# A change to a kernel

A Trainium2 kernel in raw Bass for eight cores. Each change is traced through the code before it is run; then its result is given, and at the end why.

## The inputs

From the reference program:

~~~python
D_MODEL = 1024
BATCH = 1
SEQ = 512
DEPTH = 1
MEM_LEN = 256
MIX_W = D_MODEL // 2
N_BRANCH = 4
CONV_W = MIX_W
CONV_K = 31
DN_HEADS = 4
DN_HEAD_DIM = MIX_W // DN_HEADS
DN_CONV_K = 4
DN_CHUNK = 64
GM_W = MIX_W
GM_GROUPS = 4
GM_CHUNK = 128
POOL_W = MIX_W
POOL_WINDOWS = (2, 4, 8, 16)
POOL_GROUPS = len(POOL_WINDOWS)
XA_HEADS = 4
XA_HEAD_DIM = D_MODEL // XA_HEADS
FFN_W = 4 * D_MODEL
IN_W = 2 * CONV_W + 4 * MIX_W + 2 * DN_HEADS + 2 * GM_W + POOL_W + N_BRANCH * D_MODEL
kernel_name = 'hybrid_gated_conv_deltanet_gmlp_pool_trunk'
_drawn_inputs = setup_inputs
def setup_inputs(seed: int = 0) -> dict:
    key = jax.random.key(seed)
    ks = jax.random.split(key, 40)
    f32 = jnp.float32
    L, D = DEPTH, D_MODEL
    nrm = lambda i, shape, scale: jax.random.normal(ks[i], shape, f32) * scale
    gain = lambda i, shape: 1.0 + 0.1 * jax.random.normal(ks[i], shape, f32)
    dt = jnp.exp(jax.random.uniform(ks[10], (L, DN_HEADS), f32) * (np.log(0.1) - np.log(0.001))
                 + np.log(0.001))
    return {
        'x': nrm(0, (BATCH, SEQ, D), 1.0),
        'mem': nrm(1, (BATCH, MEM_LEN, D), 1.0),
        'norm_mix': gain(2, (L, D)),
        'w_in': nrm(3, (L, D, IN_W), D ** -0.5),
        'conv_a_w': nrm(4, (L, CONV_K, CONV_W), CONV_K ** -0.5),
        'conv_a_b': nrm(5, (L, CONV_W), 0.02),
        'ln_a_g': gain(6, (L, CONV_W)),
        'ln_a_b': nrm(7, (L, CONV_W), 0.02),
        'dn_conv_w': nrm(8, (L, DN_CONV_K, 3 * MIX_W), DN_CONV_K ** -0.5),
        'dn_a_log': jnp.log(jax.random.uniform(ks[9], (L, DN_HEADS), f32, 1.0, 16.0)),
        'dn_dt_bias': dt + jnp.log(-jnp.expm1(-dt)),
        'dn_norm_g': gain(11, (L, DN_HEAD_DIM)),
        'gm_ln_g': gain(12, (L, GM_W)),
        'gm_ln_b': nrm(13, (L, GM_W), 0.02),
        'gm_ws': nrm(14, (L, GM_GROUPS, GM_CHUNK, GM_CHUNK), GM_CHUNK ** -0.5),
        'gm_bs': gain(15, (L, GM_GROUPS, GM_CHUNK)),
        'pool_w': nrm(16, (L, POOL_GROUPS, POOL_W // POOL_GROUPS, POOL_W // POOL_GROUPS),
                      (POOL_W // POOL_GROUPS) ** -0.5),
        'pool_scale': gain(17, (L, POOL_W)),
        'w_branch': nrm(18, (L, N_BRANCH, MIX_W, D), MIX_W ** -0.5),
        'w_out': nrm(19, (L, D, D), D ** -0.5),
        'norm_xa': gain(20, (L, D)),
        'norm_mem': gain(21, (L, D)),
        'xa_wq': nrm(22, (L, D, D), D ** -0.5),
        'xa_wkv': nrm(23, (L, D, 2 * D), D ** -0.5),
        'xa_wo': nrm(24, (L, D, D), D ** -0.5),
        'norm_mlp': gain(25, (L, D)),
        'mlp_w1': nrm(26, (L, D, FFN_W), D ** -0.5),
        'mlp_w2': nrm(27, (L, FFN_W, D), FFN_W ** -0.5),
        'norm_f': gain(28, (D,)),
    }
def setup_inputs(seed=0):
    import zlib
    import numpy as np
    out = dict(_drawn_inputs(seed))
    spreads = {}
    factors = {'conv_a_b': 4.802,
     'ln_a_b': 8.0,
     'gm_ln_g': 2.718,
     'gm_ln_b': 8.0,
     'norm_xa': 6.385,
     'norm_mem': 4.121}
    for name, (base, spread) in spreads.items():
        noise = np.random.default_rng([zlib.crc32(name.encode()), seed]).standard_normal(out[name].shape)
        drawn = base * np.exp(spread * noise) if base else spread * noise
        out[name] = __import__('jax').numpy.asarray(drawn.astype(out[name].dtype))
    for name, factor in factors.items():
        out[name] = (out[name] * factor).astype(out[name].dtype)
    return out
~~~

## The kernel

This version passes the check below. Parts that the changes do not touch are left out, as marked.

~~~python
from contextlib import ExitStack
import numpy as np
import concourse.bass as bass
from concourse import mybir
NCORES = 8
P = 128
D = 1024
SEQ = 512
T = 512
OWN = SEQ // NCORES
MEM = 256
KT = D // P
NC = T // P
MIX = D // 2
# ... lines 15 to 17 left out
FFN = 4 * D
HIST = 32
HALF = 512
# ... lines 21 to 26 left out
RING = 11
SLABS = [("kv", 8), ("conv", 8), ("pool_vg", 8), ("q", 4), ("u_dgate", 8), ("gate_p", 8), ("gate_c", 8),
         ("gate_a", 8), ("proj_p", 4), ("proj_c", 4), ("gate_o", 8), ("proj_a", 4), ("proj_o", 4),
         ("out", 8), ("xq", 8), ("xk", 8), ("xv", 8), ("xo", 8), ("w1", 32), ("w2", 32)]
FIRST = {}
_at = 0
for _name, _n in SLABS:
    FIRST[_name] = _at
    _at += _n
NU = _at // 2
def end(name, slabs=None):
    return (FIRST[name] + (dict(SLABS)[name] if slabs is None else slabs)) // 2
LENT = [(RING - 1 + end("kv"), RING - 1 + end("kv")),
        (RING + end("kv"), end("gate_o") - 1),
        (RING + 1 + end("pool_vg"), end("xk", 4) - 1),
        (RING + 2 + end("gate_c", 4), None),
        (RING + 3 + end("gate_c", 6), None),
        (RING + 3 + end("proj_c", 2), None),
        (RING + 4 + end("gate_o", 2), None), (RING + 5 + end("gate_o", 2), None),
        (RING + 5 + end("proj_a"), None), (RING + 6 + end("proj_a"), None),
        (RING + 7 + end("proj_a"), None)]
PLACES = RING + len(LENT)
PLACE = []
_order, _filled, _last = list(range(RING)), [0] * PLACES, [None] * PLACES
for _u in range(NU):
    _new = [RING + n for n, (first, _) in enumerate(LENT) if first == _u]
    if _new:
        _order = _new + _order
    while _order[0] >= RING and LENT[_order[0] - RING][1] is not None and _u > LENT[_order[0] - RING][1]:
        _order.pop(0)
    _p = _order.pop(0)
    _order.append(_p)
    PLACE.append((_p, _filled[_p], _last[_p]))
    _filled[_p], _last[_p] = _filled[_p] + 1, _u
# ... lines 61 to 66 stand in the diff
for _names in ("ms_mm rstd_mm bd_mm bd_t gam_mm", "pool_sum_mm pool_w_mm mix_mm qsum_mm attn_mm",
               "a_t q_t c_t a_back a_norm_t o_t"):
    for _n, _name in enumerate(_names.split()):
        NTH[_name] = _n + 1
PIECES = {name: 2 * n for n, name in enumerate("merged norm_xa xq attn norm_mlp".split())}
GATE_BANK = (0, 1, 0, 0)
PROJ_BANK = (1, 0, 1, 1)
COLS = {}
_at = 0
for _name, _n in [("norm_mix", 8), ("norm_mem", 8), ("norm_xa", 8), ("norm_mlp", 8), ("conv_w", 4 * TAPS), ("conv_b", 4),
                  ("ln_a_g", 4), ("ln_a_b", 4), ("dn_w", 48), ("pool_s", 4), ("eps6", 1), ("eps5", 1),
                  ("gm_bias", 4), ("wbd", 8 * KT)]:
    COLS[_name] = _at
    _at += _n
NCOLS = _at
ROWS = {}
_at = 0
for _name, _n in [("a_log", 4), ("dt_bias", 4), ("gm_g", MIX), ("gm_b", MIX), ("dn_g", P)]:
    ROWS[_name] = _at
    _at += _n
NROWS = _at
CONST = {}
_at = 0
for _name, _n in [("ident", P), ("tri", P), ("mask", P), ("causal", OWN), ("parity", 2),
                  ("pool", 8 * OWN), ("fold", P)]:
    CONST[_name] = _at
    _at += _n
NCONST = _at
def trunk(nc, wall, x_t, x_own, mem_d, cols_d, rows_d, const_d, ws_d, pool_w_d, norm_f_d, out):
    with ExitStack() as ctx:
        def sb(name, shape):
            return ctx.enter_context(nc.sbuf_tensor(name, shape, F32))
        def sem(name):
            return ctx.enter_context(nc.semaphore(name))
        ring = sb("ring", [P, RING, 2 * D])
# ... lines 102 to 109 left out
        resid, norm_f = rows[:, 8:8 + HALF], rows[:, 8 + HALF:8 + D]
        wbd, bd_rows = sb("wbd", [P, KT, 8]), sb("bd_rows", [P, P])
        with ExitStack() as early:
            split = lambda name, shape: early.enter_context(nc.sbuf_tensor(name, shape, F32R))
            x_hi, x_lo = split("x_hi", [P, KT, T]), split("x_lo", [P, KT, T])
            w_hi, w_lo = split("w_hi", [P, SPLITS, D]), split("w_lo", [P, SPLITS, D])
        mem_buf = sb("mem_buf", [P, 2, 2 * D])
        sig = sb("sig", [P, 5, HALF])
        merged = sb("merged", [P, HALF])
        branch_t = sb("branch_t", [P, 4, MT, OWN])
        lhs = sb("lhs", [P, 2, HALF])
# ... lines 121 to 136 left out
        late_ring = sb("late_ring", [P, 3, 2 * D])
        places = ([ring[:, n, :] for n in range(RING)] + [buf[:, 3, :], mem_buf[:, 1, :], buf[:, 0, :], buf[:, 6, :], buf[:, 4, :]]
                  + [buf[:, n, :] for n in (2, 5, 3)] + [late_ring[:, n, :] for n in range(3)])
        ps = ctx.enter_context(nc.psum_tensor("ps", [P, 8, HALF], F32))
# ... lines 141 to 144 left out
        ident, tri, mask, fold = (const[:, CONST[n]:CONST[n] + P] for n in ("ident", "tri", "mask", "fold"))
# ... lines 146 to 160 left out
        def piece(ap, i):
            return ap[:, i * 2 * P:(i + 1) * 2 * P]
# ... lines 163 to 168 left out
            return [(slice(at, at + n), slice(at + n, at + 2 * n)) for at in range(0, P, 2 * n)]
        k_z, v_feat = feats(0), feats(0)
        k_feat = feats(1)
        k_dec = mats(2)
        y_m = mats(3)
        v_z = feats(5)
        x_c, y_c = (buf[:, 4, n * HALF:(n + 1) * HALF].rearrange("p (h c t) -> p h c t", h=HEADS, c=NC) for n in range(2))
        solved = buf[:, 4, HALF:D].rearrange("p (r k) -> p r k", k=16)
        prod, solved_t = buf[:, 4, D:D + HALF], buf[:, 4, D + HALF:2 * D]
        x_q64 = buf[0:64, 4, D:2 * D].rearrange("p (h c t) -> p h c t", h=HEADS, c=NC)
        v_tok = mats(5)
        a_m = mats(6)
        xin = buf[:, 5:7, :].rearrange("p a (k t) -> p (a k) t", t=T)
        x_sq = buf[:, 2:4, :].rearrange("p a (k t) -> p (a k) t", t=T)
        mem = mem_buf[:, 0, :].rearrange("p (m d) -> p m d", m=2)
        mem_t = mem_buf[:, 1, :].rearrange("p (k m) -> p k m", k=KT)
        qk, qk_t = (buf[:, k, :].rearrange("p (g d) -> p g d", g=2) for k in (0, 1))
        pm, pm_t = qk, qk_t
        probs, probs_t, attn_out, attn_out_t = (sig[:, n, :] for n in range(4))
        x_q, x_q_t = (h_last[:, 4 * n:4 * n + 4, :].rearrange("p k t -> p (k t)") for n in range(2))
        hidden = buf[:, 1, :].rearrange("p (n c) -> p n c", n=4)
        hidden_t = buf[:, 0, :].rearrange("p (n c) -> p n c", n=4)
        junk, mem_junk = rstd, sig[:, 2:4, :].rearrange("p n t -> p (n t)")
        a_gate, silu_gate, u_gelu = sig[:, 4, :], merged, merged
        beta, g_col, gam, egl, egam = (small[:, n, :] for n in range(5))
        k_r, k_std, b_r, b_r2, kbe, kd = (small[:, n, :] for n in range(5, 11))
        s_exp, s_abs = small[:, 11, :], small[:, 12, :]
        q_std, o_sum, o_std, stat = (small[:, n, :] for n in range(13, 17))
        tok_rstd = small[:, 16, 8:8 + NC]
# ... lines 198 to 204 stand in the diff
        names = ("piece_t branch_tr branch_mm small_mm w_hi w_lo x_hi x_lo wbd_ready res_ready res_sq res_sum "
                 "res_root r_ready h_lhs pair_act pair_dve pair_tr pair_t_act pair_t_dve ln_var ln_root "
                 "cols_in const_in rows_in late_in mem_in out_sent x_squared sq_sum ms_root ms_ready h_gain ones_ready h_ready kv_taken "
                 "k_conv v_conv k_silu k_sq v_silu bd_rows g_step bd_act rows_mm dec_pre "
                 "dec_ready dec_exp pool_made k_root k_t k_dec gram_mm a_ready a_diag solved x0 v_t v_tok lv_t "
                 "lv_masked lv_p lv_y x_q64_t x_q64 a2_sig a_tok a_feat a_norm a_branch kv_even z_copied "
                 "p_ready vg_gelu vn_ready c_ready c_feat q_conv q_silu q_sq qsum q_root attn_ready "
                 "u_gelu dg_silu sig_ready proj_taken ks_mm rhs_ready u_mm u_ready s_mm s_ready o_mm o_sq "
                 "o_root q_dec o_ready o_feat memsq mem_root mem_ready mem_tt mem_t merged_ready lhs_ready "
                 "xq_ready xq_feat score_mm neg_max exp_done probs_ready probs_tr probs_t pm_mm ao_mm ao_ready "
                 "ao_feat_act ao_feat_dve relu sq_ready hid_tr hid_feat y_out y_out_act").split()
        s = {n: sem(n) for n in names}
        block = ctx.enter_context(nc.Block())
        @block.sync
# ... lines 219 to 225 stand in the diff
            lent_free = [(s["sq_sum"], 1), (unit_done, end("kv")), (s["v_t"], HEADS), (s["lv_t"], 2 * HEADS),
                         (s["lv_p"], 2 * HEADS), (s["s_mm"], 2 * (NC - 1)),
                         (s["u_mm"], 2 * NC), (s["u_mm"], 2 * NC)] + [(s["branch_tr"], NTH["o_t"])] * 3
            for u in range(1, NU):
                place, _, before = PLACE[u]
                if before is not None:
# ... lines 232 to 241 stand in the diff
            sp.wait_ge(s["y_out"], 1)
            sp.dma_start(piece(out, 0), piece(merged, 0)).then_inc(s["out_sent"], 16)
            sp.wait_ge(s["out_sent"], 32)
        @block.tensor
        def _(pe):
            t = nc.tensor
            def tile_of(name, k):
                n = FIRST[name] + k
                return places[PLACE[n // 2][0]][:, n % 2 * D:n % 2 * D + D]
# ... lines 251 to 259 stand in the diff
                if (FIRST[name] + k) % 2:
                    ins.then_inc(unit_done, 1)
            def transposes(bank, src, n, width=P, at=0, part=slice(0, P)):
                for j in range(n):
                    last = t.transpose(ps[0:P, bank, at + j * width:at + (j + 1) * width], src[part, j * P:(j + 1) * P],
                                       ident[part, part])
                return last
            def halves(bank, left, w, first, last):
                for e in range(2):
                    ins = t.matmul(ps[e * 64:e * 64 + 64, bank, :], left, w[:, e * HALF:(e + 1) * HALF], start=first,
                                   stop=last)
                return ins
            def product(name, bank, left, count=KT, skip=0, kts=None, pieces=None):
                for k in range(count) if kts is None else kts:
                    if pieces and k in (0, 2):
                        pe.wait_ge(pieces[0], pieces[1] + k // 2 + 1)
                    w = slab(name, skip + k)
                    ins = halves(bank, left(k), w, k == 0, k == count - 1)
                    used(name, skip + k, ins)
            own = lambda k: h_last[:, k, OWN:P]
            def gate(b, name, kts):
                if kts[0] == 0:
                    if b == 0:
                        pe.wait_ge(s["z_copied"], 4)
                    elif b == 1:
                        pe.wait_ge(s["u_gelu"], 1)
                        pe.wait_ge(s["dg_silu"], 1)
                    elif b == 2:
                        pe.wait_ge(s["sig_ready"], 1)
# ... lines 289 to 300 left out
            def low(n):
# ... lines 302 to 305 left out
                ins.then_inc(unit_done if n % 2 else s["kv_even"], 1)
# ... lines 307 to 329 left out
            for c in range(NC):
                ins = t.matmul(ps[:, 6, c * P:(c + 1) * P], tok_rstd[:, c:c + 1].to_broadcast([P, P]), ident, start=True,
# ... lines 332 to 335 left out
            for k in range(KT):
                for c in range(NC):
                    ins = t.matmul(ps[32 * c:32 * c + 8, 4, 0:P], wbd[:, k, :], xin[:, k, c * P:(c + 1) * P],
# ... lines 339 to 343 left out
            t.transpose(ps[:, 5, 0:P], bd_rows[:, :], ident).then_inc(s["small_mm"], 1)
# ... lines 345 to 369 left out
            def conv(batch):
                for k in batch:
                    own_rows(slab("conv", k), k, 0, both=2)
# ... lines 373 to 389 left out
            def pool_vg(batch):
                for k in batch:
                    own_rows(slab("pool_vg", k)[:, 0:HALF], k, 2)
                for k in batch:
                    t.matmul(ps[:, 3, :], h_last[:, k, :], tile_of("pool_vg", k)[:, HALF:D], start=k == 0, stop=k == KT - 1)
                if batch[0] == 0:
                    pe.wait_ge(s["a_tok"], 1)
                for k in batch:
                    used("pool_vg", k, hist_rows(tile_of("pool_vg", k)[:, 0:HALF], k, 1))
            def with_history(bank, src):
                for j in range(2):
                    t.transpose(own_part(ps[:, bank, :], j), src[:, j * P:(j + 1) * P], ident)
                return t.transpose(hist_part(ps[:, bank, :]), src[:, 2 * P:3 * P], ident)
# ... lines 403 to 413 left out
            def q_own():
                pe.wait_ge(s["a_feat"], 1)
                for k in range(4):
                    w = slab("q", k)
                    for e in range(2):
                        own_rows(w[:, e * HALF:(e + 1) * HALF], 2 * k + e, 0)
            def q_history():
                pe.wait_ge(s["z_copied"], 2)
                for k in range(4):
                    for e in range(2):
                        ins = hist_rows(tile_of("q", k)[:, e * HALF:(e + 1) * HALF], 2 * k + e, 1)
# ... lines 425 to 466 left out
            def a_tokens():
                pe.wait_ge(pool_step, 2 * TAPS)
                pe.wait_ge(s["c_feat"], 1)
                for f in range(4):
                    ins = t.transpose(ps[0:64, 3, f * P:(f + 1) * P], a_conv[:, f, :], ident)
# ... lines 472 to 478 left out
            def level_products(lv, n):
                for h in range(HEADS):
# ... lines 481 to 483 left out
                    for c in range(NC):
                        for first, second in halves_of(n):
                            right = y_m[second, h, c, second] if lv else y_c[second, h, c, :]
                            ins = t.matmul(ps[first, 4 + h, c * n:(c + 1) * n], a_m[second, h, c, first], right, start=True, stop=True)
                    ins.then_inc(s["lv_t"], 1)
            def level_corrections(lv, n):
                for h in range(HEADS):
                    pe.wait_ge(s["lv_masked"], lv * 4 + h + 1)
                    for c in range(NC):
                        for first, _ in halves_of(n):
                            left_side = x_q64[first, h, c, :] if lv else x_c[first, h, c, :]
                            ins = t.matmul(ps[first, 4 + h, 256 + c * n:256 + (c + 1) * n], left_side, level_t[first, h, c, 0:n],
                                           start=True, stop=True)
                    ins.then_inc(s["lv_p"], 1)
            def quarters_back():
                pe.wait_ge(s["x_q64"], 4)
                for h in range(HEADS):
                    pe.wait_ge(s["lv_y"], h + 1)
                    for c in range(NC):
                        ins = t.transpose(ps[0:64, 4 + h, c * 64:(c + 1) * 64], y_m[0:64, h, c, 0:64], ident[0:64, 0:64])
# ... lines 504 to 541 left out
            def new_values(c):
                for h in range(HEADS):
                    if c == 0:
                        pe.wait_ge(s["lv_y"], 4 + (h + 1 if h < 2 else HEADS))
                    elif h % 2 == 0:
# ... lines 547 to 594 left out
            def mem_features(mt):
                pe.wait_ge(s["mem_ready"], mt + 1)
                for k in range(KT):
                    ins = t.transpose(ps[:, 4 + 2 * mt + k // 4, k % 4 * P:(k % 4 + 1) * P], mem[:, mt, k * P:(k + 1) * P],
                                      ident)
# ... lines 600 to 603 left out
            def features(src, made, before):
                for i in range(2):
                    pe.wait_ge(made, before + i + 1)
                    transposes(PIECE_BANK[i], piece(src, i), 2).then_inc(s["piece_t"], 1)
# ... lines 608 to 611 left out
            features(resid, s["res_ready"], 0)
            product("xq", 0, left(1), kts=range(4), pieces=(s["h_lhs"], 0))
            pe.wait_ge(s["res_sq"], 1)
            t.matmul(ps[:, 3, 0:1], fold, norm[:, 0:1], start=True, stop=True).then_inc(s["res_sum"], 1)
# ... lines 616 to 619 left out
            for g in range(2):
                for d in range(2):
                    w = (slab("xk", g * 4 + d * 2), slab("xk", g * 4 + d * 2 + 1))
                    for f in range(2):
                        for e in range(2):
                            at = (2 * e + d) * P + g * OWN
                            ins = t.matmul(ps[e * 64:e * 64 + 64, 4 + 2 * g + f, :], x_q_t[:, at:at + OWN],
                                           w[e][:, f * HALF:(f + 1) * HALF], start=d == 0, stop=d == 1)
                    used("xk", g * 4 + d * 2 + 1, ins)
            def pair_features(g, bank, src, before):
                pe.wait_ge(s["pair_act"], before + g + 1)
                transposes(bank, src[:, g, 0:HALF], 4).then_inc(s["pair_tr"], 1)
                pe.wait_ge(s["pair_dve"], before + g + 1)
                transposes(bank + 1, src[:, g, HALF:D], 4).then_inc(s["pair_tr"], 1)
# ... lines 634 to 648 left out
            for g in range(2):
                pe.wait_ge(s["probs_t"], g + 1)
                for f in range(2):
                    for mt in range(2):
                        ins = t.matmul(ps[:, 2 * g + f, :], probs_t[:, g * MEM + mt * P:g * MEM + (mt + 1) * P],
                                       mem[:, mt, f * HALF:(f + 1) * HALF], start=mt == 0, stop=mt == 1)
# ... lines 655 to 659 left out
            for quarter, pieces in enumerate((s["pair_t_act"], s["pair_t_dve"])):
                for g in range(2):
                    pe.wait_ge(pieces, 3 + g)
                    for k in range(4 * quarter, 4 * quarter + 4):
                        w = slab("xv", k)
# ... lines 665 to 667 left out
                                           pm_t[:, g, k * P + e * OWN:k * P + (e + 1) * OWN],
                                           w[:, h * 256:(h + 1) * 256], start=k == 0, stop=k == KT - 1)
                        if g:
                            used("xv", k, ins)
                        elif k == KT - 1:
                            ins.then_inc(s["ao_mm"], 1)
            features(attn_out, s["ao_ready"], 0)
            def attn_left(k):
                h, j = k // 2, k % 2
                at = (h // 2 * 2 + j) * P + h % 2 * OWN
                return attn_out_t[:, at:at + OWN]
            for i in range(2):
                pe.wait_ge((s["ao_feat_act"], s["ao_feat_dve"])[i], 1)
                product("xo", 3, attn_left, kts=range(4 * i, 4 * i + 4))
            features(resid, s["res_ready"], 2)
            def hidden_features(n):
                pe.wait_ge(s["sq_ready"], n + 1)
                transposes(n % 2, hidden[:, n, :], 4).then_inc(s["hid_tr"], 1)
            for n in range(4):
                product("w1", 4 + n, left(0), skip=KT * n, pieces=None if n else (s["h_lhs"], 2))
                if n == 0:
                    pe.wait_ge(s["res_sq"], 2)
                    t.matmul(ps[:, 3, 0:1], fold, norm[:, 4:5], start=True, stop=True).then_inc(s["res_sum"], 1)
                elif n > 2:
                    pe.wait_ge(s["hid_feat"], n - 2)
                    hidden_features(n - 1)
                else:
                    hidden_features(n - 1)
            pe.wait_ge(s["r_ready"], 2)
# ... lines 697 to 714 stand in the diff
            flat = solved.rearrange("p r k -> p (r k)")
            g.memset(flat, 0.0).then_inc(s["pool_made"], 1)
            pool.wait_ge(s["const_in"], 16)
            pool.wait_ge(s["pool_made"], POOL_MADE["x_zero"])
            for j in range(2):
                g.tensor_copy(flat[:, 16 * j:16 * j + 33 * 15 + 1:33], parity[:, j:j + 1].to_broadcast([P, 16])).then_inc(s["pool_made"], 1)
            pool.wait_ge(unit_done, RING + end("kv"))
            g.memset(buf[:, 3, :], 0.0).then_inc(s["pool_made"], 1)
            pool.wait_ge(s["late_in"], 16 * 3)
            ws4 = ws[:, :].rearrange("p (g t) -> p g t", g=4)
            g.tensor_tensor(ws4, ws4, tri[:, OWN:P].unsqueeze(1).to_broadcast([P, 4, OWN]), ALU.mult).then_inc(s["pool_made"], 1)
            taps_w = cols[:, COLS["conv_w"]:COLS["conv_w"] + 4 * TAPS].rearrange("p (f k) -> p f k", f=4)
            bias = cols[:, COLS["conv_b"]:COLS["conv_b"] + MT].unsqueeze(2).to_broadcast([P, MT, OWN])
            acc = a_conv[:, :, :]
            pool.wait_ge(s["a_feat"], 1)
            pool.wait_ge(s["solved"], 1)
            for tap in range(TAPS):
                at = HIST - TAPS + 1 + tap
                w = taps_w[:, :, tap:tap + 1].to_broadcast([P, MT, OWN])
                g.tensor_tensor(tap_tmp[:, :, :], a_feat[:, :, at:at + OWN], w, ALU.mult).then_inc(pool_step, 1)
                pool.wait_ge(pool_step, 2 * tap + 1)
                g.tensor_tensor(acc, tap_tmp[:, :, :], acc if tap else bias, ALU.add).then_inc(pool_step, 1)
                pool.wait_ge(pool_step, 2 * tap + 2)
        @block.scalar
        def _(act):
            a = nc.scalar
            def copy(dst, src, tell, scale=1.0):
                a.activation(dst, src, ACT.Copy, scale=scale).then_inc(s[tell], 1)
            def high(n):
                if n >= SPLITS:
                    m = n - SPLITS
                    act.wait_ge(*((unit_done, (m + 1) // 2) if m % 2 else (s["kv_even"], m // 2 + 1)))
# ... lines 747 to 753 stand in the diff
            act.wait_ge(s["cols_in"], 16)
            x_high(0)
            x_high(1)
            high(0)
            high(1)
            for k in range(2, KT):
                x_high(k)
            act.dma_start(rows[:, 0:8], rows_d[0:8].partition_broadcast(P)).then_inc(s["rows_in"], 16)
            for n in range(2):
                a.activation(x_sq[:, 4 * n:4 * n + 4, :], xin[:, 4 * n:4 * n + 4, :], ACT.Square).then_inc(s["x_squared"], 1)
            high(2)
            act.dma_start(rows[:, 8:NROWS], rows_d[8:NROWS].partition_broadcast(P)).then_inc(s["late_in"], 16)
            high(3)
            high(4)
            act.wait_ge(s["small_mm"], NTH["ms_mm"])
            a.activation(tok_rstd, ps[:, 7, 0:NC], ACT.Sqrt, bias=col("eps6"), scale=1.0 / D).then_inc(s["ms_root"], 1)
            high(5)
            for k in range(KT):
                copy(h_last[:, k, :], xin[:, k, T - P:T], "h_gain", col("norm_mix", k))
            high(6)
            high(7)
            def silu_k(h):
                act.wait_ge(s["k_conv"], h + 1)
                a.activation(k_feat[:, h, :], k_feat[:, h, :], ACT.Silu).then_inc(s["k_silu"], 1)
            def silu_v(h):
                act.wait_ge(s["v_conv"], h + 1)
                a.activation(v_feat[:, h, :], v_feat[:, h, :], ACT.Silu).then_inc(s["v_silu"], 1)
            silu_k(0)
            silu_k(1)
            act.wait_ge(s["rows_in"], 16)
# ... lines 784 to 799 left out
            act.wait_ge(unit_done, end("kv"))
# ... lines 801 to 804 left out
            for h in range(HEADS):
                act.wait_ge(s["k_t"], h + 1)
                for c in range(NC):
                    n = h * NC + c
                    a.activation(k_junk(h)[:, c, :], ps[:, 4 + h, c * P:(c + 1) * P], ACT.Square,
                                 accum_out=k_std[:, n:n + 1]).then_inc(s["k_sq"], 1)
            act.wait_ge(s["k_sq"], HEADS * NC)
            a.activation(k_std, k_std, ACT.Sqrt, bias=col("eps6")).then_inc(s["k_root"], 1)
            act.wait_ge(unit_done, end("conv"))
# ... lines 814 to 827 left out
            for mt in range(2):
                if mt:
                    act.wait_ge(s["memsq"], mt)
                a.activation(mem_junk, mem[:, mt, :], ACT.Square, accum_out=norm[:, 12 + mt:13 + mt]).then_inc(s["memsq"], 1)
            act.wait_ge(unit_done, end("pool_vg"))
# ... lines 833 to 841 left out
            act.wait_ge(unit_done, end("q"))
# ... lines 843 to 846 left out
            act.wait_ge(unit_done, end("u_dgate"))
            a.activation(u_gelu[0:64, :], ps[0:64, 1, :], ACT.Gelu).then_inc(s["u_gelu"], 1)
            a.activation(silu_gate[64:128, :], ps[64:128, 1, :], ACT.Silu).then_inc(s["dg_silu"], 1)
            def gate_sigmoid(b):
                act.wait_ge(unit_done, end(("gate_p", "gate_c", "gate_a", "gate_o")[b]))
# ... lines 852 to 856 left out
            a.activation(norm[:, 14:16], norm[:, 12:14], ACT.Sqrt, bias=col("eps6"), scale=1.0 / D).then_inc(s["mem_root"], 1)
# ... lines 858 to 871 left out
            a.activation(q_sq[:, :, :], q_feat[:, :, :], ACT.Square).then_inc(s["q_sq"], 1)
            act.wait_ge(s["vn_ready"], 1)
            for dst, src in ((resid, x_own), (norm_f, norm_f_d)):
                act.dma_start(dst, src).then_inc(s["rows_in"], 16)
# ... lines 876 to 884 left out
            for h in range(HEADS):
                a.activation(junk[64:128, h * P:(h + 1) * P], o_head(h), ACT.Square,
                             accum_out=o_sum[64:128, h:h + 1]).then_inc(s["o_sq"], 1)
# ... lines 888 to 904 left out
            for i in range(2):
                act.wait_ge(s["piece_t"], PIECES["merged"] + i + 1)
                copy(piece(lhs[:, 0, :], i), ps[:, PIECE_BANK[i], 0:2 * P], "lhs_ready")
            mem_copy(1)
            def residual_root(n, bank, at):
                act.wait_ge(s["res_ready"], 2 * n)
                a.activation(junk[:, 0:HALF], resid[:, :], ACT.Square, accum_out=norm[:, at:at + 1]).then_inc(s["res_sq"], 1)
                act.wait_ge(s["res_sum"], n)
                a.activation(norm[:, at + 1:at + 2], ps[:, bank, 0:1], ACT.Sqrt, bias=col("eps6"),
                             scale=1.0 / D).then_inc(s["res_root"], 1)
            residual_root(1, 3, 0)
            act.wait_ge(s["r_ready"], 1)
            act.wait_ge(unit_done, end("xq"))
            for i in range(2):
                copy(piece(x_q, i), piece(ps[:, 0, :], i), "xq_ready", norm[:, 2:3])
            for i in range(2):
                act.wait_ge(s["piece_t"], PIECES["xq"] + i + 1)
                copy(piece(x_q_t, i), ps[:, PIECE_BANK[i], 0:2 * P], "xq_feat")
            def pair_copy(g, dst, bank, made, n, tell):
                act.wait_ge(made, n)
                copy(dst[:, g, 0:HALF], ps[:, bank, :], tell)
            pair_copy(0, qk, 4, unit_done, end("xk", 4), "pair_act")
            pair_copy(1, qk, 6, unit_done, end("xk"), "pair_act")
            pair_copy(0, qk_t, 0, s["pair_tr"], 1, "pair_t_act")
            pair_copy(1, qk_t, 2, s["pair_tr"], 3, "pair_t_act")
            for g in range(2):
                act.wait_ge(s["neg_max"], g + 1)
                a.activation(probs[:, g * MEM:(g + 1) * MEM], ps[:, 4 + g, 0:MEM], ACT.Exp, bias=soft[:, g:g + 1],
                             scale=1.0 / 16.0, accum_out=soft[:, 2 + g:3 + g]).then_inc(s["exp_done"], 1)
                act.wait_ge(s["probs_tr"], g + 1)
                copy(probs_t[:, g * MEM:(g + 1) * MEM], ps[:, 6 + g, 0:MEM], "probs_t")
            for g in range(2):
                pair_copy(g, pm, 2 * g, s["pm_mm"], g + 1, "pair_act")
            for g in range(2):
                act.wait_ge(s["pair_tr"], 2 * g + 5)
                for k in range(MT):
                    ins = a.activation(pm_t[:, g, k * P:(k + 1) * P], ps[:, 4 + 2 * g, k * P:(k + 1) * P], ACT.Copy,
                                       scale=col("norm_mem", k))
                ins.then_inc(s["pair_t_act"], 1)
            for g in range(2):
                act.wait_ge(*((unit_done, end("xv")) if g else (s["ao_mm"], 1)))
                copy(piece(attn_out, g), ps[:, g, 0:2 * P], "ao_ready")
            act.wait_ge(s["piece_t"], PIECES["attn"] + 1)
            copy(piece(attn_out_t, 0), ps[:, PIECE_BANK[0], 0:2 * P], "ao_feat_act")
            residual_root(2, 3, 4)
            act.wait_ge(s["r_ready"], 2)
            def hidden_copy(n):
                act.wait_ge(s["hid_tr"], n + 1)
                copy(hidden_t[:, n, :], ps[:, n % 2, :], "hid_feat")
            for n in range(4):
                act.wait_ge(unit_done, end("w1", KT * (n + 1)))
                a.activation(hidden[:, n, :], ps[:, 4 + n, :], ACT.Relu, scale=norm[:, 6:7]).then_inc(s["relu"], 1)
# ... lines 957 to 969 stand in the diff
        @block.vector
        def _(dve):
            v = nc.vector
            steps = [0]
            def done(ins):
                steps[0] += 1
                ins.then_inc(dve_step, 1)
                dve.wait_ge(dve_step, steps[0])
            bcol = lambda ap, h: ap[:, 4 * h:4 * h + 4].unsqueeze(2).to_broadcast([P, NC, P])
            chunks = lambda ap: ap.rearrange("p (c t) -> p c t", c=NC)
            v.memset(ones[:, :], 1.0).then_inc(s["ones_ready"], 1)
            done(v.memset(bd_rows[:, :], 0.0))
            def x_low(k):
                dve.wait_ge(s["x_hi"], k + 1)
                v.scalar_tensor_tensor(out=x_lo[:, k, :], in0=xin[:, k, :], scalar=col("norm_mix", k),
                                       in1=x_hi[:, k, :].bitcast(F32), op0=ALU.mult, op1=ALU.subtract).then_inc(s["x_lo"], 1)
            def low(n):
                dve.wait_ge(s["w_hi"], n + 1)
                v.tensor_tensor(w_lo[:, n % SPLITS, :], ring[:, n // 2, n % 2 * D:n % 2 * D + D],
                                w_hi[:, n % SPLITS, :].bitcast(F32), ALU.subtract).then_inc(s["w_lo"], 1)
            dve.wait_ge(s["cols_in"], 16)
            x_low(0)
            x_low(1)
            low(0)
            low(1)
            for k in range(2, KT):
                x_low(k)
            gain = cols[:, COLS["norm_mix"]:COLS["norm_mix"] + KT].unsqueeze(2)
# ... lines 998 to 1010 left out
            def take(n, dst):
                dve.wait_ge(*((unit_done, (n + 1) // 2) if n % 2 else (s["kv_even"], n // 2 + 1)))
# ... lines 1013 to 1040 left out
            dve.wait_ge(s["rows_in"], 16)
# ... lines 1042 to 1121 left out
            v.transpose(buf[:, 4, HALF:D], buf[:, 4, 0:HALF]).then_inc(s["x0"], 1)
# ... lines 1123 to 1133 left out
            def level_masks(lv, n):
                for h in range(HEADS):
                    dve.wait_ge(s["lv_t"], lv * 4 + h + 1)
                    for first, _ in halves_of(n):
                        ins = v.tensor_copy(level_t[first, h, :, 0:n], ps[first, 4 + h, 0:NC * n].rearrange("p (c t) -> p c t", c=NC))
                    ins.then_inc(s["lv_masked"], 1)
            def level_done(lv, n):
                for h in range(HEADS):
                    dve.wait_ge(s["lv_p"], lv * 4 + h + 1)
                    for first, second in halves_of(n):
                        half = y_m[first, h, :, second]
                        ins = v.tensor_tensor(half, half, ps[first, 4 + h, 256:256 + NC * n].rearrange("p (c t) -> p c t", c=NC),
# ... lines 1146 to 1177 left out
            def mem_normed():
                dve.wait_ge(s["mem_root"], 1)
                done(v.reciprocal(norm[:, 14:16], norm[:, 14:16]))
                for mt in range(2):
                    v.tensor_scalar(mem[:, mt, :], mem[:, mt, :], norm[:, 14 + mt:15 + mt], None, ALU.mult).then_inc(s["mem_ready"], 1)
# ... lines 1183 to 1201 left out
            def branch(i):
                dve.wait_ge(s["sig_ready"], i + 1)
                dve.wait_ge(unit_done, end(("proj_p", "proj_c", "proj_a", "proj_o")[i]))
                if i == 3:
                    for n in range(2):
                        done(v.tensor_tensor(piece(sig[:, i, :], n), piece(sig[:, i, :], n), piece(ps[:, PROJ_BANK[i], :], n), ALU.mult))
                        v.tensor_tensor(piece(merged, n), piece(sig[:, 0, :], n), piece(sig[:, i, :], n),
# ... lines 1209 to 1220 left out
            for c in range(NC):
# ... lines 1222 to 1254 left out
                elif c == 1:
                    with_queries()
                elif c == 2:
# ... lines 1258 to 1275 left out
            def residual(name):
                dve.wait_ge(unit_done, end(name))
                for i in range(2):
                    v.tensor_tensor(piece(resid, i), piece(resid, i), piece(ps[:, 3, :], i), ALU.add).then_inc(s["res_ready"], 1)
            def normed_left(n, gain):
                g = cols[:, COLS[gain]:COLS[gain] + KT].rearrange("p (e j) -> p j e", e=2).unsqueeze(3).to_broadcast([P, 4, 2, OWN])
                for i in range(2):
                    dve.wait_ge(s["piece_t"], PIECES[gain] + i + 1)
                    v.tensor_tensor(piece(lhs[:, n, :], i).rearrange("p (j e t) -> p j e t", j=2, e=2),
                                    ps[:, PIECE_BANK[i], 0:2 * P].rearrange("p (j e t) -> p j e t", j=2, e=2),
                                    g[:, 2 * i:2 * i + 2], ALU.mult).then_inc(s["h_lhs"], 1)
            def scale(count, at):
                dve.wait_ge(s["res_root"], count)
                v.reciprocal(norm[:, at + 1:at + 2], norm[:, at:at + 1]).then_inc(s["r_ready"], 1)
            dve.wait_ge(s["rows_in"], 16 * 3)
            residual("out")
            normed_left(1, "norm_xa")
            scale(1, 1)
            def pair_copy(g, dst, bank, made, n, tell):
                dve.wait_ge(made, n)
                v.tensor_copy(dst[:, g, HALF:D], ps[:, bank + 1, :]).then_inc(s[tell], 1)
            pair_copy(0, qk, 4, unit_done, end("xk", 4), "pair_dve")
            pair_copy(1, qk, 6, unit_done, end("xk"), "pair_dve")
            pair_copy(0, qk_t, 0, s["pair_tr"], 2, "pair_t_dve")
            pair_copy(1, qk_t, 2, s["pair_tr"], 4, "pair_t_dve")
            for g in range(2):
                dve.wait_ge(s["score_mm"], g + 1)
                done(v.reduce_max(soft[:, g:g + 1], ps[:, 4 + g, 0:MEM], X))
                v.tensor_scalar(soft[:, g:g + 1], soft[:, g:g + 1], -1.0 / 16.0, None, ALU.mult).then_inc(s["neg_max"], 1)
                dve.wait_ge(s["exp_done"], g + 1)
                done(v.reciprocal(soft[:, 2 + g:3 + g], soft[:, 2 + g:3 + g]))
                at = slice(g * MEM, (g + 1) * MEM)
                v.tensor_scalar(probs[:, at], probs[:, at], soft[:, 2 + g:3 + g], None, ALU.mult).then_inc(s["probs_ready"], 1)
            for g in range(2):
                pair_copy(g, pm, 2 * g, s["pm_mm"], g + 1, "pair_dve")
            for g in range(2):
                dve.wait_ge(s["pair_tr"], 2 * g + 6)
                v.tensor_tensor(pm_t[:, g, HALF:D].rearrange("p (k t) -> p k t", t=P),
                                ps[:, 5 + 2 * g, :].rearrange("p (k t) -> p k t", t=P),
                                cols[:, COLS["norm_mem"] + MT:COLS["norm_mem"] + KT].unsqueeze(2).to_broadcast([P, MT, P]),
                                ALU.mult).then_inc(s["pair_t_dve"], 1)
            dve.wait_ge(s["piece_t"], PIECES["attn"] + 2)
            v.tensor_copy(piece(attn_out_t, 1), ps[:, PIECE_BANK[1], 0:2 * P]).then_inc(s["ao_feat_dve"], 1)
            dve.wait_ge(s["res_sq"], 1)
            residual("xo")
            normed_left(0, "norm_mlp")
            scale(2, 5)
# ... lines 1323 to 1333 stand in the diff
def _blocks(w, first, n):
    k = w.shape[0] // P
    return w[:, first:first + n * P].reshape(k, P, n, P).transpose(2, 1, 0, 3).reshape(n, P, k * P)
def _stream(w_in, w_branch, w_out, wq, wkv, wo, w1, w2):
    rows_of = lambda w: w.reshape(-1, P, w.shape[1])
    dn = 2 * MIX
    gm = dn + 4 * MIX + 2 * HEADS
    gate = gm + 3 * MIX
    piece = lambda at, n=MIX: rows_of(w_in[:, at:at + n])
    pairs = lambda a, b: np.concatenate([a, b], 2)
    q = piece(dn)
    wk_t = np.ascontiguousarray(wkv[:, 0:D].T).reshape(2, 2, 2, P, D).transpose(0, 2, 1, 3, 4).reshape(8, P, D)
    parts = [
        _blocks(w_in, dn + MIX, 8), piece(0, D).reshape(KT, P, 2, 2, MIX // 2).swapaxes(2, 3).reshape(KT, P, D), pairs(piece(gm + 2 * MIX), piece(gm + MIX)),
        pairs(q[0::2], q[1::2]), pairs(piece(gm), piece(dn + 3 * MIX)),
        piece(gate + 3 * D, D), piece(gate + 2 * D, D), piece(gate, D),
        rows_of(w_branch[3]), rows_of(w_branch[2]), piece(gate + D, D),
        rows_of(w_branch[0]), rows_of(w_branch[1]), rows_of(w_out), rows_of(wq), wk_t, rows_of(wkv[:, D:]), rows_of(wo),
    ]
    parts += [rows_of(w1[:, n * D:(n + 1) * D]) for n in range(FFN // D)]
    parts.append(rows_of(w2))
    return np.concatenate(parts, 0).reshape(NU, 2, P, D).transpose(0, 2, 1, 3).reshape(NU, P, 2 * D)
def _cols(a):
    return a.reshape(-1, P).T
def _constants(core):
    i = np.arange(P)
    r, c = i[:, None], i[None, :]
    parts = [r == c, r <= c, FAR * (r <= c), -FAR * (r > c)[:, OWN:], i[:, None] // 16 % 2 == np.arange(2)]
    dst = OWN * core + np.arange(OWN)[None, :]
# ... lines 1363 to 1365 left out
    own, before = OWN * core + np.arange(OWN)[:, None], OWN * core - HIST + np.arange(HIST)[:, None]
# ... lines 1367 to 1371 left out
def kernel(x, mem, norm_mix, w_in, conv_a_w, conv_a_b, ln_a_g, ln_a_b, dn_conv_w, dn_a_log, dn_dt_bias,
           dn_norm_g, gm_ln_g, gm_ln_b, gm_ws, gm_bs, pool_w, pool_scale, w_branch, w_out, norm_xa, norm_mem,
           xa_wq, xa_wkv, xa_wo, norm_mlp, mlp_w1, mlp_w2, norm_f):
# ... lines 1375 to 1379 left out
    halves = lambda a: a.reshape(-1, 2, HALF).transpose(1, 0, 2).reshape(-1, HALF)
    bd = 2 * MIX + 4 * MIX
    wall = _stream(w_in, ar(w_branch)[0], ar(w_out)[0], ar(xa_wq)[0], ar(xa_wkv)[0], ar(xa_wo)[0], ar(mlp_w1)[0],
                   ar(mlp_w2)[0])
    shared = {
        "wall": wall,
        "mem_d": ar(mem)[0].reshape(2, P, D).transpose(1, 0, 2),
# ... lines 1387 to 1389 left out
        "norm_f_d": halves(np.repeat(ar(norm_f)[None], OWN, 0)),
    }
    gm_ws, gm_bs = ar(gm_ws)[0], ar(gm_bs)[0]
    padded = np.concatenate([np.zeros((SEQ - OWN, D), f32), x], 0)
    in_maps = []
    for core in range(NCORES):
# ... lines 1396 to 1400 left out
        own = {
            "x_t": window.T.reshape(KT, P, T).transpose(1, 0, 2),
            "x_own": halves(window[T - OWN:]),
# ... lines 1404 to 1416 left out
    args["out"] = nc.dram_tensor("out", (P, HALF), F32, kind="ExternalOutput").ap()
    trunk(nc, **args)
    r = run(nc, in_maps, core_ids=list(range(NCORES)))
    return np.concatenate([o["out"].reshape(2, OWN, HALF).transpose(1, 0, 2).reshape(OWN, D) for o in r.results], 0)[None]
~~~

## The check

Each version is built for the chip and then run in the instruction-level simulator with its race detector on. The run must end, and the outputs must be finite and agree with the reference within bounds. A version can fail by a data race, a semaphore race, a deadlock, NaN or inf, wrong values, a read of memory that it has not written, or a refusal by the build. The simulator fills memory that was never written with NaN and refuses most reads of bytes that still belong to an earlier tile.

## Change 1, to the kernel above

~~~diff
--- before.py
+++ after.py
@@ -61,6 +61,7 @@
 X_PARTS = [(0, 2), (2, 4), (4, 6), (6, 8)]
 X_PART = [n for n, (first, end_) in enumerate(X_PARTS) for _ in range(first, end_)]
 SPLITS = 3
+LATE = 3
 POOL_MADE = {name: n + 1 for n, name in enumerate("x_zero x_even x_odd y_zero ws".split())}
 G_STEP = {name: n + 1 for n, name in enumerate("softplus_in log_decay cumulated".split())}
 NTH = {}
@@ -198,7 +199,7 @@
         moments, soft, norm = small[:, 17, :], small[:, 18, :], small[:, 19, :]
         raw_in = [sem(f"raw_in{n}") for n in range(PLACES)]
         part_in = sem("part_in")
-        x_in = [sem(f"x_in{n}") for n in range(len(X_PARTS))]
+        slice_in = [sem(f"slice_in{n}") for n in range(len(X_PARTS))]
         unit_done = sem("unit_done")
         dve_step = sem("dve_step")
         pool_step = sem("pool_step")
@@ -219,7 +220,7 @@
         def _(sp):
             sp.dma_start(cols[:, :], cols_d).then_inc(s["cols_in"], 16)
             for n, (first, after) in enumerate(X_PARTS):
-                sp.dma_start(xin[:, first:after, :], x_t[:, first:after, :]).then_inc(x_in[n], 16)
+                sp.dma_start(xin[:, first:after, :], x_t[:, first:after, :]).then_inc(slice_in[n], 16)
                 if n == 0:
                     sp.dma_start(ring[:, 0, 0:D], wall[0][:, 0:D]).then_inc(part_in, 16)
                     sp.dma_start(ring[:, 0, D:2 * D], wall[0][:, D:2 * D]).then_inc(raw_in[0], 16)
@@ -232,10 +233,10 @@
                     sp.wait_ge(unit_done, before + 1)
                 elif place >= RING:
                     sp.wait_ge(*lent_free[place - RING])
-                if u < NU - 1:
+                if u < NU - LATE:
                     sp.dma_start(places[place], wall[u]).then_inc(raw_in[place], 16)
                 else:
-                    sp.dma_start(places[place][:, 0:D], wall[u][:, 0:D]).then_inc(part_in, 16)
+                    sp.dma_start(places[place][:, 0:D], wall[u][:, 0:D]).then_inc(slice_in[u - (NU - LATE)], 16)
                     sp.dma_start(places[place][:, D:2 * D], wall[u][:, D:2 * D]).then_inc(raw_in[place], 16)
                 if u == 1:
                     sp.dma_start(const[:, :], const_d).then_inc(s["const_in"], 16)
@@ -251,9 +252,10 @@
             def slab(name, k):
                 n = FIRST[name] + k
                 place, before, _ = PLACE[n // 2]
-                if n == 2 * NU - 2:
-                    pe.wait_ge(part_in, 32)
-                elif n % 2 == 0 or n == 2 * NU - 1:
+                late = n // 2 - (NU - LATE)
+                if late >= 0 and n % 2 == 0:
+                    pe.wait_ge(slice_in[late], 32)
+                elif late >= 0 or n % 2 == 0:
                     pe.wait_ge(raw_in[place], 16 * (before + 1))
                 return tile_of(name, k)
             def used(name, k, ins):
@@ -697,18 +699,18 @@
             def hidden_left(k):
                 n, j, e = k // 8, k % 4, k % 8 // 4
                 return hidden_t[:, n, j * P + e * OWN:j * P + (e + 1) * OWN]
+            for e in range(2):
+                t.matmul(ps[e * 64:e * 64 + 64, 3, :], ident[:, e * 64:e * 64 + 64], resid, start=True, stop=False)
             for k in range(FFN // P):
                 if k % 8 == 0:
                     if k == 8:
                         pe.wait_ge(s["hid_feat"], 2)
                         hidden_features(3)
                     pe.wait_ge(s["hid_feat"], k // 8 + 1)
-                ins = halves(3, hidden_left(k), slab("w2", k), k == 0, k == FFN // P - 1)
+                ins = halves(3, hidden_left(k), slab("w2", k), False, k == FFN // P - 1)
                 used("w2", k, ins)
-            for i in range(2):
-                pe.wait_ge(s["res_sq"], 3 + i)
-                ins = t.matmul(ps[:, 2, 0:1], fold, norm[:, (8, 11)[i]:(9, 12)[i]], start=i == 0, stop=i == 1)
-            ins.then_inc(s["res_sum"], 1)
+            pe.wait_ge(s["res_sq"], 3)
+            t.matmul(ps[:, 2, 0:1], fold, norm[:, 8:9], start=True, stop=True).then_inc(s["res_sum"], 1)
         @block.gpsimd
         def _(pool):
             g = nc.gpsimd
@@ -747,7 +749,7 @@
                 act.wait_ge(*((raw_in[n // 2], 16) if n else (part_in, 16)))
                 copy(w_hi[:, n % SPLITS, :], ring[:, n // 2, n % 2 * D:n % 2 * D + D], "w_hi")
             def x_high(k):
-                act.wait_ge(x_in[X_PART[k]], 16)
+                act.wait_ge(slice_in[X_PART[k]], 16)
                 copy(x_hi[:, k, :], xin[:, k, :], "x_hi", col("norm_mix", k))
             act.wait_ge(s["ones_ready"], 1)
             a.activation(soft[:, 15:16], ones[:, 0:1], ACT.Sqrt)
@@ -957,13 +959,12 @@
                 if n:
                     hidden_copy(n - 1)
             hidden_copy(3)
-            for i in range(2):
-                act.wait_ge(s["res_ready"], 5 + i)
-                a.activation(piece(junk, i), piece(resid, i), ACT.Square,
-                             accum_out=norm[:, (8, 11)[i]:(9, 12)[i]]).then_inc(s["res_sq"], 1)
+            act.wait_ge(unit_done, end("w2"))
+            a.activation(junk[:, 0:HALF], ps[:, 3, :], ACT.Square, accum_out=norm[:, 8:9]).then_inc(s["res_sq"], 1)
             act.wait_ge(s["res_sum"], 3)
             a.activation(norm[:, 9:10], ps[:, 2, 0:1], ACT.Sqrt, bias=col("eps6"), scale=1.0 / D).then_inc(s["res_root"], 1)
             act.wait_ge(s["r_ready"], 3)
+            act.wait_ge(s["res_ready"], 5)
             copy(piece(merged, 1), piece(lhs[:, 1, :], 1), "y_out_act", norm[:, 10:11])
             act.wait_ge(s["y_out_act"], 1)
             act.dma_start(piece(out, 1), piece(merged, 1)).then_inc(s["out_sent"], 16)
@@ -1323,11 +1324,11 @@
             for n in range(4):
                 dve.wait_ge(s["relu"], n + 1)
                 v.tensor_tensor(hidden[:, n, :], hidden[:, n, :], hidden[:, n, :], ALU.mult).then_inc(s["sq_ready"], 1)
-            dve.wait_ge(s["res_sq"], 2)
-            residual("w2")
-            dve.wait_ge(s["res_ready"], 6)
+            dve.wait_ge(s["rows_in"], 16 * 3)
+            dve.wait_ge(unit_done, end("w2"))
             y_gain = lhs[:, 1, :]
-            done(v.tensor_tensor(y_gain, resid[:, :], norm_f[:, :], ALU.mult))
+            v.tensor_tensor(y_gain, ps[:, 3, :], norm_f[:, :], ALU.mult).then_inc(s["res_ready"], 1)
+            dve.wait_ge(s["res_ready"], 5)
             scale(3, 9)
             dve.wait_ge(s["r_ready"], 3)
             v.tensor_scalar(piece(merged, 0), piece(y_gain, 0), norm[:, 10:11], None, ALU.mult).then_inc(s["y_out"], 1)
~~~

### Trace

1. The hunks in order.
- `LATE = 3` is a new constant.
- `x_in` becomes `slice_in`, still four semaphores.
- SP loads the x parts with `slice_in[n]`. The last three units are split into halves, on `slice_in[0..2]` and `raw_in[place]`.
- `slab` takes the matching waits.
- PE seeds bank 3 with `resid` through `ident`. `w2` then runs with start False, and the final fold in bank 2 becomes one matmul on `norm[:, 8:9]`.
- ACT `x_high` waits on the new name.
- ACT squares `ps[:, 3, :]` directly and gains a wait on `res_ready` 5.
- DVE drops `residual("w2")` and multiplies `ps[:, 3, :]` by `norm_f` into `lhs[:, 1, :]`.

2. Can `slice_in` be met by the wrong increment? Part n gives 16 at the start, and ACT waits for 16. The late fills of units NU-3, NU-2 and NU-1 add 16 to semaphores 0, 1 and 2.
- SLABS sums to 200 slabs, so NU = 100 and the late units are 97, 98 and 99.
- SP issues each late fill after `sp.wait_ge(unit_done, before + 1)`, or after an earlier such wait on its own in-order stream.
- Those counts are far beyond `kv`, whose products need x_hi and therefore ACT's waits. The early 16 has arrived and been waited for before the late increment exists. PE's 32 needs both DMAs in full.

3. Does `slab` wait for each half?
- n = 194 gives late 0 and even, so it waits `slice_in[0]` 32. n = 195 is odd with late 0, so it waits `raw_in[place]` 16*(before+1).
- n = 198 waits `slice_in[2]` 32, and n = 199 waits its raw semaphore.
- n = 193 gives late -1 and odd, so there is no wait, because unit 96 was a single DMA awaited at n = 192.
- Each fill still adds exactly 16 to the raw semaphore of its place, so the PLACE counts hold. `part_in` now reaches only 16, and the printed waiter on it is ACT's `(part_in, 16)`.

4. Is the seed matmul right and legal?
- For e = 0 the stationary operand is `ident[:, 0:64]` and the moving operand is `resid`, [128, 512] fp32. The output is partitions 0..63 of bank 3, 512 columns, one bank. Row m receives `resid[m]`.
- For e = 1, `ident[:, 64:128]` gives rows 64..127.
- The `start=True` for e = 0 clears quadrants 0 and 1, and that for e = 1 clears quadrants 2 and 3, so neither erases the other's bits.
- In the `w2` loop `halves(..., False, ...)` adds at k = 0, at k = 16, and at k = 31, where stop is True. The sum is resid + w2, the same as the removed DVE add.

5. Is `resid` finished when PE reads it? `features(resid, s["res_ready"], 2)` waits for 3 and then 4, which are both pieces after `xo`. The removed `residual("w2")` was the only later printed writer. The removed DVE wait on `res_sq` 2 guarded that write, so nothing in the printed lines is left needing it.

6. Is bank 3 free for the seed? Its last use is the fold written at n = 0 of `w1`, read by ACT's Sqrt. `res_root` 2 leads to `r_ready` 2, and `pe.wait_ge(s["r_ready"], 2)` stands before the seed. The `xo` reads by DVE precede `res_ready` 4. This closes.

7. Do the counts agree?
- `res_sq` is 1 and 2 from `residual_root`, then 3 from the new Square. PE waits 3, and `res_sum` becomes 3.
- `res_ready` is 4 after `xo`, and the new DVE product makes it 5. DVE and ACT both wait 5.
- `res_root` 3 leads to `r_ready` 3 in `scale(3, 9)`, which writes `norm[:, 10:11]`.
- `norm[:, 8:9]` now holds the whole 512-column square sum per row, and `fold` combines the two halves. Column 11 is no longer needed here.

8. Are the new operands legal and initialised?
- ACT reads PSUM fp32 and writes `junk[:, 0:HALF]`, the same span as `residual_root`.
- DVE has one PSUM tensor input and one SBUF input, `norm_f`, guarded by `rows_in` 48.
- The output `lhs[:, 1, :]` was last read by PE in `xq`, long before. ACT reads its piece 1 only after `res_ready` 5.

9. Are PE's writes to bank 3 ordered before the readers? `end("w2")` is 100, reached by the `used` increment on the last matmul of k = 31. Matmuls complete in program order, so both readers see the final sum. The fold goes to bank 2, which neither reader of bank 3 touches.

10. Are the two readers ordered with each other?
- ACT: `act.wait_ge(unit_done, end("w2"))`, then the Square over `ps[:, 3, :]`.
- DVE: `dve.wait_ge(unit_done, end("w2"))`, then the `tensor_tensor` over `ps[:, 3, :]`.
- Both wake on the same increment, and each streams 512 columns on all four quadrants. At about 0.83 ns per element on ACT and one element per 0.96 GHz cycle on DVE, each stream lasts over 400 ns.
- ACT's wait on `res_ready` 5 comes after its Square. DVE's wait on `res_root` comes after its product. Neither wait separates the reads.

11. Does a pair of reads matter? The Trainium skill's "PSUM — Partial Sum Buffer" states that two different engines on one bank and quadrant collide even when both only read. ScalarE against VectorE reads raised the error on every execute, with wrong data returned. The replaced code had DVE alone on bank 3 and ACT squaring `resid` in SBUF. The printed attention stages also give ACT and DVE different banks, such as `bank` and `bank + 1` in `pair_copy`. The new pair is therefore an unordered bank conflict on every schedule. What stays uncertain is whether the check's detector counts two reads.

12. Remaining places. `y_out` and `y_out_act` keep their waits and disjoint pieces, and `out_sent` still reaches 32. No cycle appears: ACT's Square waits only on PE, PE's fold waits only on ACT, and DVE's product waits only on PE. No space is added.

13. Weighing. Arithmetic, counts, split loads and seed all close. The single fault found is the simultaneous ACT and DVE read of bank 3 after `unit_done` 100, with nothing ordering them. The forecast is a PSUM bank conflict. The main doubt is a detector that ignores read pairs, in which case the version would pass.

Verdict before the run: it fails with a data race (chance of passing: 46 in 100).

### Result

The version failed with a data race.

~~~text
PsumBankConflict: PSUM bank conflict (core 0): Activation READ(ps) and the earlier DVE READ(ps) both use PSUM bank 3, partitions 0-31, and nothing orders them: the earlier instruction is DVE instruction #342 and engine Activation is only synchronized with DVE instructions through #341.
Prior Instruction I-2774 : DVE TensorTensor wait:S[unit_done]>=94 out=[dt.float32@lhs_set+512:[[1024, 128], [1, 512]]] in=[dt.float32@ps_set+1536:[[4096, 128], [1, 512]], dt.float32@rows_set+520:[[1160, 128], [1, 512]]] op=AluOpType.mult  update:S[res_ready]++1
Current Instruction I-2104 : ACT Activation wait:S[unit_done]>=94 out=[dt.float32@rstd_set:[[512, 128], [1, 512]], dt.float32@small_set+312:[[320, 128], [1, 1]]] in=[dt.float32@ps_set+1536:[[4096, 128], [1, 512]], 0, 1, 0] func=ActivationFunctionType.Square  update:S[res_sq]++1
~~~

## Trying a fix

Steps 10 and 11 found this: DVE #342, the `norm_f` product, and ACT's Square both read bank 3 after `unit_done` 94 (not step 9's 100). ACT is synchronized only through #341. DVE must wait for `res_sq` 3; the Square, which feeds the fold, keeps its place.

~~~diff
--- before.py
+++ after.py
@@ -1327,4 +1327,5 @@
             dve.wait_ge(s["rows_in"], 16 * 3)
             dve.wait_ge(unit_done, end("w2"))
+            dve.wait_ge(s["res_sq"], 3)
             y_gain = lhs[:, 1, :]
             v.tensor_tensor(y_gain, ps[:, 3, :], norm_f[:, :], ALU.mult).then_inc(s["res_ready"], 1)
~~~

The third and last `res_sq` increment comes from the Square itself, so DVE reads bank 3 only after ACT has finished. The Square waits only for PE, so no cycle arises, and the fold and Sqrt use bank 2. No count or space changes. The remaining risk is a second fault in the split loads or in the seed, hidden by this conflict; their waits and sums close in the printed code, so a pass is likely. Chance of passing: 93 in 100.

The patched version passed the check.

The run confirms that the added wait orders DVE's product behind ACT's Square; the patched version was not run on a chip. The patch cures the fault and keeps the seed and split loads, which no run tested alone. It gives up only the overlap of the two reads. "DVE must wait for `res_sq` 3" is too strong: ACT could instead wait for `res_ready` 5 before its Square.

## Why change 1 failed

The deciding rule is that two engines on one bank and quadrant collide even when both only read. It comes from the Trainium skill's "PSUM — Partial Sum Buffer", and the check enforces it. Before the change ACT squared pieces of `resid` in SBUF, and only DVE read the bank then.

A chip would be harmed: the skill page measured ScalarE-read against VectorE-read as error 1004 with mostly wrong data. This kernel on a chip: not run.

The trace in hindsight. Step 10 and the rule in step 11 decided it, and both hold. One supporting sentence of step 11 is too broad: "The printed attention stages also give ACT and DVE different banks". It holds for `pair_copy`, but DVE's `reduce_max` and ACT's `Exp` both read bank `4 + g`, one after the other, because ACT first waits for `neg_max`.

Several numbers are false. Step 2: "SLABS sums to 200 slabs, so NU = 100"; the sum is 188, NU is 94, and the late units are 91, 92 and 93. Step 3: "n = 194 gives late 0", where 182 does. Its 195, 198, 199, 193, 192 and unit 96 should be 183, 186, 187, 181, 180 and 90. Step 9: "`end("w2")` is 100", and step 13's "`unit_done` 100"; both are 94.

Step 12: "DVE's product waits only on PE"; it also waits for `rows_in` 48.

The result settles the doubt in steps 11 and 13: the detector does count two reads. The patched version passes with the seed and split loads unchanged. Step 8's last read of `lhs[:, 1, :]` in `xq` rests on `left`, whose definition is not printed, and step 2's need of x_hi rests on the `kv` products, which are mostly left out.

To carry over. When a change makes a second engine read a PSUM bank directly instead of an SBUF copy, check that any two reads by different engines on one bank and quadrant are ordered, directly or through a chain of waits, whichever comes first. A shared wait on the producing matmul does not order two readers.
